# A change to a kernel

A Trainium2 kernel in raw Bass. Each change is traced through the code before it is run; then its result is given, and at the end why.

## The inputs

From the reference program:

~~~python
D_MODEL = 2048
BATCH = 1
SEQ = 256
DEPTH = 1
N_META = 16
BLOCK = 128
PAD = BLOCK - N_META
EPS = 1e-6
NEG = -1e30
FOX_HEADS = 8
FOX_HEAD_DIM = D_MODEL // 16
FOX_WIDTH = FOX_HEADS * FOX_HEAD_DIM
CONV_CH = D_MODEL // 2
CONV_K = 3
GLA_HEADS = 4
GLA_DK = D_MODEL // 16
GLA_DV = D_MODEL // 8
GLA_RANK = 16
GLA_TAU = 16.0
D_FF = D_MODEL * 11 // 4
MLP_CONV_K = 3
SPLIT_SIZES = (FOX_WIDTH, FOX_WIDTH, FOX_WIDTH, FOX_HEADS,
               CONV_CH, CONV_CH, CONV_CH,
               GLA_HEADS * GLA_DK, GLA_HEADS * GLA_DK, GLA_HEADS * GLA_DV, GLA_HEADS * GLA_DV, GLA_RANK,
               D_MODEL, D_MODEL, D_MODEL)
N_IN = sum(SPLIT_SIZES)
SPLIT_POINTS = tuple(sum(SPLIT_SIZES[:i + 1]) for i in range(len(SPLIT_SIZES) - 1))
FOX_F_START = 3 * FOX_WIDTH
kernel_name = 'hybrid_fox_shortconv_gla_block'
_drawn_inputs = setup_inputs
def setup_inputs(seed: int = 0) -> dict:
    key = jax.random.key(seed)
    ks = jax.random.split(key, 20)
    def nrm(k, shape, scale):
        return jax.random.normal(k, shape, jnp.float32) * scale
    w_in = nrm(ks[3], (DEPTH, D_MODEL, N_IN), D_MODEL ** -0.5)
    w_in = w_in.at[:, :, FOX_F_START:FOX_F_START + FOX_HEADS].multiply(0.1)
    return {
        'x': nrm(ks[0], (BATCH, SEQ, D_MODEL), 1.0),
        'meta_tokens': nrm(ks[1], (N_META, D_MODEL), 1.0),
        'norm1_g': 1.0 + nrm(ks[2], (DEPTH, D_MODEL), 0.1),
        'w_in': w_in,
        'fox_b_f': 3.0 + nrm(ks[4], (DEPTH, FOX_HEADS), 0.1),
        'gate_b': nrm(ks[5], (DEPTH, 3 * D_MODEL), 0.01),
        'conv_w': nrm(ks[6], (DEPTH, CONV_K, CONV_CH), CONV_K ** -0.5),
        'gla_w_g2': nrm(ks[7], (DEPTH, GLA_RANK, GLA_HEADS * GLA_DK), GLA_RANK ** -0.5),
        'gla_b_g': nrm(ks[8], (DEPTH, GLA_HEADS * GLA_DK), 0.1),
        'gla_norm_g': 1.0 + nrm(ks[9], (DEPTH, GLA_HEADS * GLA_DV), 0.1),
        'w_a_o': nrm(ks[10], (DEPTH, FOX_WIDTH, D_MODEL), FOX_WIDTH ** -0.5),
        'w_b_o': nrm(ks[11], (DEPTH, CONV_CH, D_MODEL), CONV_CH ** -0.5),
        'w_c_o': nrm(ks[12], (DEPTH, GLA_HEADS * GLA_DV, D_MODEL), (GLA_HEADS * GLA_DV) ** -0.5),
        'w_o': nrm(ks[13], (DEPTH, D_MODEL, D_MODEL), D_MODEL ** -0.5),
        'norm2_g': 1.0 + nrm(ks[14], (DEPTH, D_MODEL), 0.1),
        'w_up': nrm(ks[15], (DEPTH, D_MODEL, 2 * D_FF), D_MODEL ** -0.5),
        'mlp_conv_w': nrm(ks[16], (DEPTH, MLP_CONV_K, 2 * D_FF), MLP_CONV_K ** -0.5),
        'w_down': nrm(ks[17], (DEPTH, D_FF, D_MODEL), D_FF ** -0.5),
        'final_norm_g': 1.0 + nrm(ks[18], (D_MODEL,), 0.1),
    }
def setup_inputs(seed=0):
    import zlib
    import numpy as np
    out = dict(_drawn_inputs(seed))
    spreads = {}
    factors = {'fox_b_f': 50.656, 'gate_b': 24.155, 'gla_b_g': 4.522}
    for name, (base, spread) in spreads.items():
        noise = np.random.default_rng([zlib.crc32(name.encode()), seed]).standard_normal(out[name].shape)
        drawn = base * np.exp(spread * noise) if base else spread * noise
        out[name] = __import__('jax').numpy.asarray(drawn.astype(out[name].dtype))
    for name, factor in factors.items():
        out[name] = (out[name] * factor).astype(out[name].dtype)
    return out
~~~

## The kernel

This version passes the check below. Parts that the changes do not touch are left out, as marked.

~~~python
from contextlib import ExitStack
import concourse.bass as bass
from concourse import mybir
ALU = mybir.AluOpType
ACT = mybir.ActivationFunctionType
F32 = mybir.dt.float32
F32R = mybir.dt.float32r
AX_X = mybir.AxisListType.X
P = 128
EPS = 1e-6
NEG = -1e30
SLOTS = 4
# ... lines 13 to 15 left out
DCOLS = 512
# ... lines 17 to 40 left out
def hybrid_layer(nc, x, meta_tokens, norm1_g, w_in, fox_b_f, gate_b, conv_w, gla_w_g2, gla_b_g,
                 gla_norm_g, w_a_o, w_b_o, w_c_o, w_o, norm2_g, w_up, mlp_conv_w, w_down,
                 final_norm_g, out):
    _, SEQ, D = x.shape
    META = meta_tokens.shape[0]
    T = META + SEQ
# ... lines 47 to 51 left out
    GH = GK // P
    GV = w_c_o.shape[1]
# ... lines 54 to 66 left out
    DV = GV // GH
    assert META == 2 * SB and SEQ == 2 * P and FW == CH == GV == 8 * P and DV == 2 * P and CONV_K == 3
# ... lines 69 to 75 left out
    GLA_Q = SC_H + CH
    GLA_K = GLA_Q + GK
    GLA_V = GLA_K + GK
    GLA_R = GLA_V + GV
    GLA_LR = GLA_R + GV
    GATES = GLA_LR + RANK
    NWC, XC = 32, 256
    BR = Phase(None, GH, [4] * 9, double=(3,))
    GT = Phase(BR, D // COLS, [4, 4, 4, 3, 3])
# ... lines 85 to 90 stand in the diff
    SCQ, MXQ = 12, 24
    FS = T // 2
    NCV = CONV_K * CH // P
    GT_SET = tuple(BR_SET[s] + BR.trips * BR_PER[s] for s in range(2))
    WO_SET = tuple(GT_SET[s] + GT.trips * 3 for s in range(2))
    UP_SET = tuple(WO_SET[s] + WO.trips for s in range(2))
    DN_SET = tuple(UP_SET[s] + UP.trips for s in range(2))
    with ExitStack() as ctx:
        def sem(name):
            return ctx.enter_context(nc.semaphore(name))
        keep = ExitStack()
        def sb(name, shape, dt=F32, scope=None):
            return (scope or keep).enter_context(nc.sbuf_tensor(name, shape, dt))
        ps = ctx.enter_context(nc.psum_tensor("ps", [P, 8, 512], F32))
        AUX = [ps[:, 4 + b, :] for b in range(4)]
# ... lines 106 to 117 left out
        ident = sb("ident", [P, P])
# ... lines 119 to 154 left out
        brt = ExitStack()
        ball = sb("ball", [P, GH, T], F32, brt)
        crow = sb("crow", [FH, T], F32, brt)
        crow_dram = nc.dram_tensor("crow_dram", [FH, T], F32, kind="Internal").ap()
        ctok = sb("ctok", [P, 2, FH], F32, brt)
        ctok0 = sb("ctok0", [QM, FH], F32, brt)
        blockd = sb("blockd", [P, T], F32, brt)
        every = sb("every", [P, P + SB], F32, brt)
        lmask = sb("lmask", [P, NA + NB], F32, brt)
        fv = sb("fv", [P, 2, T], F32, brt)
        fk = sb("fk", [P, 2, T], F32, brt)
        fq = sb("fq", [P, 2, T], F32, brt)
# ... lines 167 to 173 stand in the diff
        pinv = sb("pinv", [P, 2, 3], F32, brt)
        gates = ExitStack()
        bh = sb("bh", [P, T], F32, gates)
        eb = sb("eb", [P, T], F32, gates)
        gates.close()
        cmask = sb("cmask", [P, 2, 432], F32, brt)
        kd = sb("kd", [P, META + P], F32, brt)
        qe = sb("qe", [P, T], F32, brt)
        kdtok = sb("kdtok", [P, P], F32, brt)
        kdtok0 = sb("kdtok0", [META, P], F32, brt)
        gvt = sb("gvt", [P, 2, DV], F32, brt)
        gvt0 = sb("gvt0", [META, DV], F32, brt)
        att = sb("att", [P, T], F32, brt)
# ... lines 187 to 192 stand in the diff
        tri = sb("tri", [P, NTRI], F32, early)
        ql = sb("ql", [P, LV, T], F32, early)
        kl = sb("kl", [P, LV, T], F32, early)
        lprod = kl[:].rearrange("p l t -> p (l t)")[:, 0:NA + NB]
        early.close()
        late = ExitStack()
        sc = sb("sc", [P, 2, 432], F32, late)
        pt = sb("pt", [P, 2, 384], F32, late)
        pt0 = sb("pt0", [META, 2, NQ], F32, late)
# ... lines 202 to 204 left out
        brt.close()
# ... lines 206 to 212 left out
        gtt.close()
        br_out.close()
        upt = ExitStack()
        act_h = sb("act_h", [P, FT, SEQ], F32R, upt)
        act_l = sb("act_l", [P, FT, SEQ], F32R, upt)
        uu = sb("uu", [P, 2, NQ], F32, upt)
        yg = sb("yg", [P, 2, SEQ], F32, upt)
        yu = sb("yu", [P, 2, SEQ], F32, upt)
        h2b = sb("h2b", [P, 4, SEQ], F32, upt)
# ... lines 222 to 228 stand in the diff
        sq3 = sb("sq3", [P, 2, DCOLS])
        ysq = sb("ysq", [P, 2, NG + 1])
        ysum = sb("ysum", [P, 2, 2])
        landed = [sem(f"landed{s}") for s in range(SLOTS)]
        hi_ready = sem("hi_ready")
        lo_ready = sem("lo_ready")
        panel_used = sem("panel_used")
        set_free = [sem("set0_free"), sem("set1_free")]
        vec = sem("vec")
# ... lines 238 to 249 left out
            sem(n) for n in ("msum_ps", "stat_inv", "stat_root", "diag_ready", "rs1_ps", "rs1_ready"))
        sel_ready = sem("sel_ready")
        xg_hi, xg_lo = sem("xg_hi"), sem("xg_lo")
        narrow_ps, nrw_ready, f_abs = sem("narrow_ps"), sem("nrw_ready"), sem("f_abs")
        z_ps, z_abs, z_min, z_exp, z_log, f_log = (sem(n) for n in ("z_ps", "z_abs", "z_min", "z_exp", "z_log", "f_log"))
        gate_ready = sem("gate_ready")
        b_ready = sem("b_ready")
        c_ready, ctok_ps, ctok_copied = sem("c_ready"), sem("ctok_ps"), sem("ctok_copied")
        bh_ready, eb_ready = sem("bh_ready"), sem("eb_ready")
# ... lines 259 to 270 stand in the diff
        h2_hi, h2_lo, h2_squared, h2sq_sum = (sem(n) for n in ("h2_hi", "h2_lo", "h2_squared", "h2sq_sum"))
        r2_ps, r2_step, r2_inv, r2_root = sem("r2_ps"), sem("r2_step"), sem("r2_inv"), sem("r2_root")
        gate_conv, gate_silu, act_full, act_hi, act_lo = (sem(n) for n in ("gate_conv", "gate_silu", "act_full", "act_hi_ok", "act_lo_ok"))
        gf_in, h2b_ready, h2t_in, y_squared, y_gained = (sem(n) for n in ("gf_in", "h2b_ready", "h2t_in", "y_squared", "y_gained"))
        fst_inv, fst_root, fst_ready, y_scaled, y_scaled_act, y_out = (
            sem(n) for n in ("fst_inv", "fst_root", "fst_ready", "y_scaled", "y_scaled_act", "y_out"))
        last_ps, last_sum, last_squared, most_ps, most_sum = (sem(n) for n in ("last_ps", "last_sum", "last_squared", "most_ps", "most_sum"))
        def panel(buf, s):
            return buf[:, s, :].rearrange("p (j n) -> p j n", j=KJ)
        def wide(buf, s):
            return buf[:, s, :].rearrange("p (j n) -> p j n", n=DCOLS)
        def store(eng, g, b):
            eng.dma_start(out[0, b * P:(b + 1) * P, g * DCOLS:(g + 1) * DCOLS], ybuf[:, g, b, :]).then_inc(y_out, 16)
# ... lines 284 to 295 left out
        def _(sp):
            def load_input(c):
                cols = slice(c * KJ * P, (c + 1) * KJ * P)
# ... lines 299 to 349 left out
            for i in range(DN.trips):
                for q in range(DN.n):
# ... lines 352 to 356 left out
                    sp.dma_start(wide(raw, s), w_down[0, k0 * P:(k0 + DK) * P, g * DCOLS:(g + 1) * DCOLS]
                                 .rearrange("(j p) n -> p j n", p=P)).then_inc(landed[s], 16)
                    if i == 0 and q == SLOTS:
                        sp.wait_ge(set_free[1], DN_SET[1])
# ... lines 361 to 366 left out
        def _(pool):
            nc.gpsimd.memset(ident[:], 0.0).then_inc(const_set, 1)
            pool.wait_ge(const_set, 1)
            nc.gpsimd.affine_select(out=ident[:], in_=ident[:], compare_op=ALU.not_equal, fill=1.0, base=0,
# ... lines 371 to 403 left out
            nc.gpsimd.tensor_tensor(nws[:], nw[:], g1[:].unsqueeze(2).broadcast_to([P, KT, NWC]), ALU.mult).then_inc(narrow_ok, 1)
            pool.wait_ge(c_ready, 1)
            nc.gpsimd.dma_start(crow_dram, crow[:]).then_inc(crow_out, 16)
            pool.wait_ge(crow_out, 16)
            pool.wait_ge(ctok_copied, 1)
            for i in range(BR.trips):
                if i > 0:
                    pool.wait_ge(cmask_ready, i)
# ... lines 412 to 417 stand in the diff
                for h in range(2):
                    for rows, at, keys, own in parts:
                        ins = nc.gpsimd.tensor_scalar(cmask[0:rows, h, at:at + keys], crep[0:rows, h, 0:keys], -1.0,
                                                      own[0:rows, 2 * i + h:2 * i + h + 1], ALU.mult, ALU.add)
                ins.then_inc(cmask_step, 1)
                pool.wait_ge(cmask_step, i + 1)
                for h in range(2):
                    for rows, at, keys, base in ((P, META + P, P, 0), (P, T + META, P, 0), (QM, T + META + P, META, Q0)):
# ... lines 426 to 428 left out
                ins.then_inc(cmask_ready, 1)
            for g in range(NG):
                pool.wait_ge(h2b_ready, 4 * g + 4)
                for b in range(2):
                    for fb in range(P // BLK):
                        for tb in range(P // BLK):
                            at = b * P + tb * BLK
                            rows = ybuf[tb * BLK:(tb + 1) * BLK, g, b, :].rearrange("p (n f) -> p n f", f=P)
                            nc.gpsimd.dma_start(rows[:, :, fb * BLK:(fb + 1) * BLK],
                                                h2b[fb * BLK:(fb + 1) * BLK, :, at:at + BLK]).then_inc(h2t_in, 16)
            pool.wait_ge(gf_in, 16)
            for g in range(NG - 1):
                pool.wait_ge(y_squared, 2 * g + 2)
                nc.gpsimd.tensor_tensor(ybuf[:, g], ybuf[:, g], gf[:, g].unsqueeze(1).broadcast_to([P, 2, DCOLS]),
                                        ALU.mult).then_inc(y_gained, 1)
        @block.scalar
        def _(act):
            def round_panel(ph, i, q):
# ... lines 447 to 449 left out
                nc.scalar.copy(hi[:, s, :], raw[:, s, :]).then_inc(hi_ready, 1)
# ... lines 451 to 456 left out
            nc.scalar.copy(g1[:], ps[:, 2, 0:KT]).then_inc(g1_ok, 1)
# ... lines 458 to 462 left out
            def copy_input(pair):
                act.wait_ge(xt_ps, pair + 1)
                nc.scalar.copy(hT[:, 2 * pair:2 * pair + 2, META:T], AUX[pair % 4].rearrange("p (k t) -> p k t", k=2)
# ... lines 466 to 481 left out
            def first_branch(q):
# ... lines 483 to 487 left out
                if q == 5:
                    act.wait_ge(par_t, 1)
                    nc.scalar.copy(par[:, N2:], AUX[0][:, N2:NPAR])
                    nc.scalar.copy(cvw[:].rearrange("p k a -> p (k a)"), AUX[0][:, NPAR:NPAR + NCV])
                    nc.scalar.copy(mcw[:].rearrange("p k a -> p (k a)"), AUX[0][:, NPAR + NCV:NPAR + NCV + CONV_K * 2 * FT]
# ... lines 493 to 512 left out
            def mixers(i, q):
# ... lines 514 to 518 left out
                    nc.scalar.activation(eb[:], bh[:], ACT.Exp).then_inc(eb_ready, 1)
                if q == 3:
                    act.wait_ge(tri_sub, i + 1)
                    nc.scalar.activation(tri[:], tri[:], ACT.Exp).then_inc(tri_exp, 1)
                if q == 4:
                    act.wait_ge(off_sub, i + 1)
                    nc.scalar.activation(ql[:, :, META:T], ql[:, :, META:T], ACT.Abs)
                    nc.scalar.activation(ql[:, LV - 1, 0:META], ql[:, LV - 1, 0:META], ACT.Abs).then_inc(off_abs, 1)
                    nc.scalar.activation(kd[:], kd[:], ACT.Exp, scale=-1.0)
# ... lines 528 to 556 stand in the diff
                    act.wait_ge(ctok_ps, 1)
                    nc.scalar.copy(ctok[:].rearrange("p b h -> p (b h)"), AUX[3][:, 0:2 * FH])
                    nc.scalar.copy(ctok0[:], AUX[3][0:QM, 2 * FH:3 * FH]).then_inc(ctok_copied, 1)
                if q in (22, 23):
                    h = q - 22
                    act.wait_ge(smax_ready, i * 2 + (h + 1))
                    for rows, a, b, t in ((P, 0, T, 0), (P, T, T + META + P, 1), (QM, T + META + P, 432, 2)):
                        ins = nc.scalar.activation(sc[0:rows, h, a:b], sc[0:rows, h, a:b], ACT.Exp,
                                                   bias=nmax[0:rows, h, t:t + 1], accum_out=psum_row[0:rows, h, t:t + 1])
# ... lines 566 to 569 left out
                if q == 27:
                    act.wait_ge(pt_ps, i + 1)
                    for h in range(2):
                        nc.scalar.copy(pt[:, h, :], AUX[h][:, 0:384])
                        ins = nc.scalar.copy(pt0[:, h, :], AUX[2 + h][0:META, 0:NQ])
                    ins.then_inc(pt_copied, 1)
                if q == 28:
                    act.wait_ge(oc_full, i + 1)
                    nc.scalar.copy(bo_h[:, 2, bass.ds(i * 2, 2), :], sil[:]).then_inc(oc_hi, 1)
                if q == 30:
                    act.wait_ge(pv_ps, i + 1)
                    nc.scalar.copy(bo_h[:, 0, bass.ds(i * 2, 2), :], ps[:, 5:8:2, Q0:T]).then_inc(oa_hi, 1)
            for i in range(BR.trips):
                for q in range(BR.n):
# ... lines 584 to 591 left out
                    if q == SCQ - 1:
                        act.wait_ge(ob_full, i + 1)
                        nc.scalar.copy(bo_h[:, 1, bass.ds(i * 2, 2), :], cy).then_inc(ob_hi, 1)
            def gate_trip(i, first):
                for q in range(GT.n):
# ... lines 597 to 601 left out
                    if q in (3, 7, 11):
                        g = q // 4
                        act.wait_ge(set_free[g % 2], i * 3 + (GT_SET[g % 2] + (1 + g // 2)))
# ... lines 605 to 608 left out
                    if q == GT.n - 1:
                        act.wait_ge(mix_full, i + 1)
                        nc.scalar.copy(mix_h[:, bass.ds(i * 2, 2), :], mixf[:]).then_inc(mix_hi, 1)
# ... lines 612 to 614 left out
            with act.Fori(0, WO.trips) as i:
                for q in range(WO.n):
                    round_panel(WO, i, q + LOOK)
                    if q % 4 == 3:
                        pair = q // 4
                        act.wait_ge(set_free[pair], i + (WO_SET[pair] + 1))
# ... lines 621 to 626 left out
            def up_trip(i, first):
                for q in range(UP.n):
# ... lines 629 to 635 left out
                    if q == UP.n - 1:
                        act.wait_ge(act_full, i + 1)
                        nc.scalar.copy(act_h[:, bass.ds(i * 2, 2), :], yu[:]).then_inc(act_hi, 1)
# ... lines 639 to 641 left out
            def down_trip(i):
                for q in range(DN.n):
# ... lines 644 to 648 left out
                    if q % DQ == DQ - 1 and g < NG - 1:
                        for b in range(2):
                            act.wait_ge(set_free[g % 2], DN_SET[g % 2] + 2 * (g // 2) + b + 1)
# ... lines 652 to 655 left out
            def square_last(b, part):
                act.wait_ge(last_sum, b + part + 1)
                cols = slice(0, DCOLS) if b == 0 else slice(part * HC, (part + 1) * HC)
# ... lines 659 to 681 left out
        def _(dve):
# ... lines 683 to 713 left out
            def evacuate(dst, ph, i, q, st, n, a=0):
                pair_done(ph, i, q)
                r = rs1[:, a:a + n].unsqueeze(1).broadcast_to([P, 2, n])
                nc.vector.tensor_tensor(dst, pset(st, n), r, ALU.mult).then_inc(set_free[st], 1)
# ... lines 718 to 720 left out
            nc.vector.tensor_reduce(fsel[:], ident[:].rearrange("p (j r) -> p r j", r=NWC)[:, 0:FH, :], AX_X, ALU.add).then_inc(sel_ready, 1)
            nc.vector.tensor_reduce(msel[:], ident[:].rearrange("p (c m) -> p m c", m=META), AX_X, ALU.add).then_inc(sel_ready, 1)
# ... lines 723 to 746 left out
            def first_branch(q):
# ... lines 748 to 754 left out
                if q == 3:
# ... lines 756 to 764 left out
                    nc.vector.tensor_scalar(diag[:, 0:META], ident[:, 0:META], sst[:, 2, 2:3], None, ALU.mult)
                    for b in range(2):
                        ins = nc.vector.tensor_scalar(diag[:, META + b * P:META + (b + 1) * P], ident[:], sst[:, 2, b:b + 1], None, ALU.mult)
# ... lines 768 to 797 left out
            def mixers(i, q):
# ... lines 799 to 807 left out
                if q == 3:
                    for n, level in enumerate(LEVELS):
                        a = 0 if level == META // 2 else META
                        own = bh[:, a:T].rearrange("p (i t) -> p i t", t=2 * level)
                        nc.vector.tensor_tensor(ql[:, n, a:T].rearrange("p (i t) -> p i t", t=2 * level), own,
                                                own[:, :, level - 1:level].broadcast_to([P, (T - a) // (2 * level), 2 * level]),
                                                ALU.subtract)
                    nc.vector.tensor_scalar(kd[:, 0:META], bh[:, 0:META], bh[:, META - 1:META], None, ALU.subtract)
                    nc.vector.tensor_scalar(kd[:, META:META + P], bh[:, META:META + P], bh[:, META + P - 1:META + P], None,
                                            ALU.subtract).then_inc(off_sub, 1)
                if q == 5:
                    dve.wait_ge(set_free[0], i * BR_PER[0] + (BR_SET[0] + 2))
                    dve.wait_ge(off_exp, i + 1)
                    nc.vector.tensor_tensor(kd[:], kd[:], gqk[:, 1, 0:META + P], ALU.mult).then_inc(kd_ready, 1)
# ... lines 822 to 837 left out
                    for r in ((0, 1), (2, 3, 4), (5, 6, 7))[q - 6]:
                        ins = nc.vector.tensor_tensor(tri_r(r), tri_r(r), k16[:, :, r:r + 1].broadcast_to([P, NSB, SB - r]), ALU.mult)
                    if q == 8:
                        link(ins)
                if q in (9, 10, 11):
                    if q == 9:
                        linked(0)
                    for r in ((0, 1), (2, 3, 4), (5, 6, 7))[q - 9]:
# ... lines 846 to 856 stand in the diff
                    link(nc.vector.tensor_tensor(lprod[:, 0:2 * P], lprod[:, 0:2 * P], lprod[:, NA + 2 * P:NA + 4 * P], ALU.add))
# ... lines 858 to 864 stand in the diff
                    nc.vector.tensor_tensor(att[:, 0:META], att[:, 0:META], lprod[:, 3 * P:NA], ALU.add)
                    nc.vector.tensor_tensor(att[:, META:T], att[:, META:T], lprod[:, 0:2 * P], ALU.add).then_inc(att_ready, 1)
                    dve.wait_ge(st0_ready, i + 1)
# ... lines 868 to 882 stand in the diff
                    link(nc.vector.tensor_tensor(on, on, rstd[:, 0:NQ].unsqueeze(1).broadcast_to([P, 2, NQ]), ALU.mult))
                if q in (21, 22):
                    h = q - 21
                    S = AUX[1 + 2 * h]
                    dve.wait_ge(score_ps, i * 2 + (h + 1))
                    dve.wait_ge(cmask_ready, i + 1)
                    nc.vector.tensor_tensor(sc[:, h, 0:T + META + P], S[:, 0:T + META + P], cmask[:, h, 0:T + META + P], ALU.add)
                    link(nc.vector.tensor_tensor(sc[0:QM, h, T + META + P:432], S[0:QM, T + META + P:432],
# ... lines 891 to 895 left out
                if q == 24:
# ... lines 897 to 904 left out
                    dve.wait_ge(set_free[1], i * BR_PER[1] + (BR_SET[1] + 4))
# ... lines 906 to 922 left out
                if q == 3:
                    pair_done(BR, i, q + SCQ)
                    nc.vector.tensor_tensor(gqk[:, 1, :], ps[:, 1, 0:T], rs1[:], ALU.mult)
                    nc.vector.scalar_tensor_tensor(out=gqk[:, 0, Q0:T], in0=ps[:, 0, Q0:T], scalar=float(P) ** -0.5, in1=rs1[:, Q0:T],
                                                   op0=ALU.mult, op1=ALU.mult).then_inc(set_free[0], 1)
                if q == 19:
                    pair_done(BR, i, q + SCQ)
                    nc.vector.scalar_tensor_tensor(out=fq[:, :, Q0:T], in0=pset(0, NQ), scalar=float(P) ** -0.5,
# ... lines 931 to 936 stand in the diff
                if q == (3 if i else 4):
                    evacuate(cc, BR, i, 3, 0, NC, C0)
                if q == 7:
                    evacuate(ch, BR, i, 7, 1, NC, C0)
                if q == 8:
                    dve.wait_ge(set_free[1], i * BR_PER[1] + (BR_SET[1] + 1))
                    dve.wait_ge(set_free[0], i * BR_PER[0] + (BR_SET[0] + 1))
                    link(nc.vector.tensor_tensor(cc, cc, ch, ALU.mult))
# ... lines 945 to 978 left out
            def gate_trip(i, first):
                if not first:
                    trip(1)
                for q in range(GT.n):
# ... lines 983 to 988 left out
                    if q == 13:
                        dve.wait_ge(gate_ready, i * 3 + 1)
                        pair_done(GT, i, q)
                        nc.vector.tensor_tensor(mixf[:], pset(1, NQ), gate[:, 0], ALU.mult).then_inc(set_free[1], 1)
                    if q == 15:
                        dve.wait_ge(gate_ready, i * 3 + 2)
                        dve.wait_ge(set_free[1], i * 3 + (GT_SET[1] + 2))
                        pair_done(GT, i, q)
                        nc.vector.tensor_tensor(mixt[:], pset(0, NQ), gate[:, 1], ALU.mult).then_inc(set_free[0], 1)
                        dve.wait_ge(gate_ready, i * 3 + 3)
                        dve.wait_ge(set_free[0], i * 3 + (GT_SET[0] + 3))
                        link(nc.vector.tensor_tensor(mixf[:], mixf[:], mixt[:], ALU.add))
                        linked(0 if first else i)
                    if q == 17:
                        pair_done(GT, i, q)
                        nc.vector.tensor_tensor(mixt[:], pset(1, NQ), gate[:, 2], ALU.mult).then_inc(set_free[1], 1)
                        dve.wait_ge(set_free[1], i * 3 + (GT_SET[1] + 3))
# ... lines 1006 to 1017 left out
            with dve.Fori(0, WO.trips) as i:
                for q in range(WO.n):
                    split_panel(WO, i, q + LOOK)
                    if q % 4 == 3:
# ... lines 1022 to 1024 left out
                        nc.vector.tensor_tensor(hT[:, at, Q0:T], hT[:, at, Q0:T], pset(pair, NQ), ALU.add).then_inc(set_free[pair], 1)
# ... lines 1026 to 1036 left out
            def up_trip(i, first, group=None):
                trip(5)
                for q in range(UP.n):
                    if group is not None and q < 4:
                        if group == 0:
                            dve.wait_ge(set_free[0], UP_SET[0])
                            dve.wait_ge(set_free[1], UP_SET[1])
# ... lines 1044 to 1062 left out
                    if q % 4 == 3:
# ... lines 1064 to 1066 left out
                        nc.vector.tensor_tensor(uu[:], pset(half, NQ), rstd[:, 0:NQ].unsqueeze(1).broadcast_to([P, 2, NQ]),
                                                ALU.mult).then_inc(set_free[half], 1)
                        dve.wait_ge(set_free[half], i + (UP_SET[half] + 1))
                        for k in range(CONV_K):
                            for n in range(2):
                                tap = mcw[:, k, bass.ds(i * 2 + (half * FT + n), 1)]
                                if k == 0:
                                    ins = nc.vector.tensor_scalar(y[:, n, :], uu[:, n, 0:SEQ], tap, None, ALU.mult)
                                else:
                                    ins = nc.vector.scalar_tensor_tensor(out=y[:, n, :], in0=uu[:, n, k:k + SEQ], scalar=tap,
# ... lines 1077 to 1094 left out
            def down_trip(i):
                for q in range(DN.n):
                    if not (i == DN.trips - 1 and q + LOOK >= DN.n):
                        split_panel(DN, i, q + LOOK)
                    if q % DQ == DQ - 1:
# ... lines 1100 to 1104 left out
                        for b in range(2):
                            nc.vector.tensor_tensor(ybuf[:, g, b, :], ybuf[:, g, b, :], ps[:, 2 * (g % 2) + b, :],
                                                    ALU.add).then_inc(set_free[g % 2], 1)
            for i in range(DN.trips):
                down_trip(i)
            def add_last(b, part):
                dve.wait_ge(last_ps, b + part + 1)
                cols = slice(0, DCOLS) if b == 0 else slice(part * HC, (part + 1) * HC)
                own = ybuf[:, NG - 1, b, cols]
                acc = ps[:, 2 * ((NG - 1) % 2) + b, :] if b == 0 else AUX[part][:, 0:HC]
                nc.vector.tensor_tensor(own, own, acc, ALU.add).then_inc(last_sum, 1)
            def add_most():
                dve.wait_ge(most_ps, 1)
                own = ybuf[:, NG - 1, 1, :]
                nc.vector.tensor_tensor(own, own, ps[:, 2 * ((NG - 1) % 2) + 1, :], ALU.add).then_inc(most_sum, 1)
# ... lines 1120 to 1165 left out
        def _(pe):
# ... lines 1167 to 1185 left out
            def keep_warm(n, bank):
                for _ in range(n):
                    nc.tensor.matmul(ps[:, bank, 0:P], ident[:], ident[:], start=True, stop=True)
            keep_warm(8, 3)
            def input_chunk(c):
                pe.wait_ge(x_in[c], 16)
                for pair in (2 * c, 2 * c + 1):
                    if pair >= 4:
                        pe.wait_ge(xt_copied, pair - 3)
                    for n in range(2):
                        cols = slice((2 * pair + n) * P, (2 * pair + n + 1) * P)
                        for b in range(2):
                            ins = nc.tensor.transpose(AUX[pair % 4][:, n * SEQ + b * P:n * SEQ + (b + 1) * P], xb[:, b, cols], ident[:])
# ... lines 1199 to 1201 left out
            nc.tensor.transpose(ps[:, 2, 0:KT], prow[0:KT, 4, :], ident[0:KT, 0:KT]).then_inc(g1_ps, 1)
            pe.wait_ge(xa_in, 16)
            for n in range(2):
                ins = nc.tensor.transpose(ps[:, 1, n * P:(n + 1) * P], xa[:, n * P:(n + 1) * P], ident[:])
# ... lines 1206 to 1212 left out
            def first_branch(q):
                if q == 4:
                    pe.wait_ge(par_in, 128)
                    pe.wait_ge(xt_copied, KT // 2)
                    nc.tensor.transpose(AUX[0][:, 0:NPAR], prow[0:NPAR, 0, :], ident[0:NPAR, 0:NPAR])
                    nc.tensor.transpose(AUX[0][:, NPAR:NPAR + NCV], prow[0:NCV, 1, :], ident[0:NCV, 0:NCV])
                    for k in range(CONV_K):
                        at = NPAR + NCV + k * 2 * FT
                        ins = nc.tensor.transpose(AUX[0][:, at:at + 2 * FT], prow[0:2 * FT, 2 + k, :], ident[0:2 * FT, 0:2 * FT])
# ... lines 1222 to 1230 left out
                                                   start=k == 0, stop=k == KT // 4 - 1, tile_position=(0, NWC * j))
                    ins.then_inc(narrow_ps, 1)
                if q == 6:
                    pe.wait_ge(nrw_ready, 1)
                    pe.wait_ge(wg2_in, 64)
                    pe.wait_ge(rs1_ready, 1)
                    pe.wait_ge(set_free[0], 1)
                    for n in range(2):
                        nc.tensor.matmul(ZB[n][0:FH, T:T + FS], fsel[:], nrw[:, n * FS:(n + 1) * FS], start=True, stop=True)
# ... lines 1240 to 1250 stand in the diff
                            tok = META + c * P
                            w = P - skip
                            nc.tensor.matmul(AUX[bank][:, at + c * w:at + (c + 1) * w], kl[:, n, tok:tok + P],
# ... lines 1254 to 1270 stand in the diff
                    pe.wait_ge(tri_ready, i + 1)
                    for r in range(SB):
                        ins = nc.tensor.matmul(subs(AUX[0][:, 0:T])[:, :, r:SB], every[:, SB - r:SB - r + P], tri_r(r),
                                               start=(r == 0), stop=(r == SB - 1))
                    ins.then_inc(tri_ps, 1)
                    nc.tensor.matmul(AUX[2][:, 0:DV], kdtok[:], gvt[:, 0, :], start=True, stop=True).then_inc(st1_ps, 1)
            def gla_output(i):
                pe.wait_ge(st1_ready, i + 1)
                pe.wait_ge(att_ready, i + 1)
                pe.wait_ge(qe_ready, i + 1)
                for e in range(2):
                    o = AUX[1 + 2 * e]
                    cols = slice(e * P, (e + 1) * P)
                    ins = nc.tensor.matmul(o[:, 0:META], gvt0[:, cols], att[0:META, 0:META], start=True, stop=True)
                    for c in range(2):
                        tok = slice(META + c * P, META + (c + 1) * P)
                        nc.tensor.matmul(o[:, tok], gvt[:, c, cols], att[:, tok], start=True, stop=False)
                        ins = nc.tensor.matmul(o[:, tok], state[:, c, cols], qe[:, tok], start=False, stop=True)
                ins.then_inc(go_ps, 1)
# ... lines 1290 to 1296 stand in the diff
                    nc.tensor.matmul(S[:, T:T + META + P], fq[:, h, META:META + P], fk[:, h, 0:META + P], start=True, stop=True)
                    nc.tensor.matmul(S[0:QM, T + META + P:432], fq[:, h, Q0:META], fk[:, h, 0:META], start=True,
                                     stop=True).then_inc(score_ps, 1)
            def fox_rows():
                pe.wait_ge(c_ready, 1)
                pe.wait_ge(z_abs, 1)
                pe.wait_ge(z_min, 1)
                for c in range(2):
                    nc.tensor.transpose(AUX[3][:, c * FH:(c + 1) * FH], crow[:, META + c * P:META + (c + 1) * P], ident[0:FH, 0:FH])
                nc.tensor.transpose(AUX[3][0:QM, 2 * FH:3 * FH], crow[:, Q0:META], ident[0:FH, 0:FH]).then_inc(ctok_ps, 1)
            def fox_transposes(i):
                pe.wait_ge(p_ready, i * 2 + 2)
                for h in range(2):
                    for n, at in enumerate((T + META, META, META + P)):
                        nc.tensor.transpose(AUX[h][:, n * P:(n + 1) * P], sc[:, h, at:at + P], ident[:])
                for h in range(2):
                    nc.tensor.transpose(AUX[2 + h][0:META, QM:QM + P], sc[:, h, T:T + META], ident[:])
                    nc.tensor.transpose(AUX[2 + h][0:META, QM + P:NQ], sc[:, h, 0:META], ident[:])
                    ins = nc.tensor.transpose(AUX[2 + h][0:META, 0:QM], sc[0:QM, h, T + META + P:432], ident[0:QM, 0:QM])
# ... lines 1316 to 1344 stand in the diff
                if q == 29:
                    fox_output(i)
                if i == 0 and q == 4:
                    fox_rows()
            window = [(C0, NC), (C0, NC), (Q0, NQ)] + [(0, T)] * 4 + [(Q0, NQ)] * 2
            for i in range(BR.trips):
                for q in range(BR.n):
                    pair = q // 4
                    st = (0, 1, 2, 0, 1, 0, 1, 0, 1)[pair]
                    before = (0, 0, 0, 1, 1, 2, 2, 3, 3)[pair]
                    if q % 4 == 0 and pair != 2 and i + before > 0:
                        pe.wait_ge(set_free[st], i * BR_PER[st] + (BR_SET[st] + before))
# ... lines 1357 to 1374 left out
            def gate_trip(i, first):
                for q in range(GT.n):
# ... lines 1377 to 1386 left out
                    if kq == 0:
                        pe.wait_ge(set_free[st], i * 3 + (GT_SET[st] + before))
# ... lines 1389 to 1396 left out
            with pe.Fori(0, WO.trips) as i:
                for q in range(WO.n):
                    st, kq = q // 4, q % 4
                    if kq == 0:
                        pe.wait_ge(set_free[st], i + WO_SET[st])
# ... lines 1402 to 1404 left out
            def up_trip(i, first):
                for q in range(UP.n):
                    st, kq = q // 4, q % 4
                    if kq == 0:
                        pe.wait_ge(set_free[st], i + UP_SET[st])
# ... lines 1410 to 1418 left out
            def down_rows(i, q, b, last=False):
                s, st = DN.slot(q), (i * 2 + q // DQ) % 2
                for j in range(DK):
                    kt = (q % DQ) * DK + j
                    w_hi, w_lo = wide(hi, s)[:, j, :], wide(lo, s)[:, j, :]
                    acc, tok = ps[:, 2 * st + b, :], slice(b * P, (b + 1) * P)
# ... lines 1425 to 1429 left out
            def last_columns(part):
                s, cols, tok = DN.slot(DN.n - 1), slice(part * HC, (part + 1) * HC), slice(P, 2 * P)
                acc = AUX[part][:, 0:HC]
# ... lines 1433 to 1439 left out
            def down_trip(i):
                for q in range(DN.n - SLOTS if i == DN.trips - 1 else DN.n):
                    g, kq = 2 * i + q // DQ, q % DQ
                    st = g % 2
                    if kq == 0:
                        pe.wait_ge(set_free[st], DN_SET[st] + 2 * (g // 2))
# ... lines 1446 to 1479 left out
~~~

## The check

Each version is built for the chip and then run in the instruction-level simulator with its race detector on. The run must end, and the outputs must be finite and agree with the reference within bounds. A version can fail by a data race, a semaphore race, a deadlock, NaN or inf, wrong values, a read of memory that it has not written, or a refusal by the build. The simulator fills memory that was never written with NaN and refuses most reads of bytes that still belong to an earlier tile.

## Change 1, to the kernel above

~~~diff
--- before.py
+++ after.py
@@ -85,6 +85,8 @@
     WO = Phase(GT, D // COLS // 2, [4, 4])
     UP = Phase(WO, DFF // COLS, [4, 4])
     DN = Phase(UP, D // DCOLS // 2, [4] * 11)
+    BLK = 32
+    VTOK_DMAS = (P // BLK) * (1 + P // BLK)
     DK = KJ * COLS // DCOLS
     DQ = FT // DK
     BR_SET, BR_PER = (0, 0), (4, 4)
@@ -167,7 +169,8 @@
         gqk = sb("gqk", [P, 2, T], F32, brt)
         gv = sb("gv", [P, 2, T], F32, brt)
         crep = sb("crep", [P, 2, T], F32, brt)
-        vtok = sb("vtok", [P, 2, 2, P], F32, brt)
+        fvm = sb("fvm", [P, 2, BLK], F32, brt)
+        vtok = sb("vtok", [P, 4, P], F32, brt)
         vtok0 = sb("vtok0", [META, 2, P], F32, brt)
         nmax = sb("nmax", [P, 2, 3], F32, brt)
         psum_row = sb("psum_row", [P, 2, 3], F32, brt)
@@ -187,6 +190,7 @@
         state = sb("state", [P, 2, DV], F32, brt)
         cc, ch = fv[:, :, 0:NC], fk[:, :, 0:NC]
         gr = gv[:, :, 0:NQ]
+        fvb = gv[:].rearrange("p h t -> p (h t)")[:, 0:2 * SEQ].rearrange("p (h t) -> p h t", h=2)
         on = cy = gqk[:, :, 0:NQ]
         early = ExitStack()
         NTRI = NSB * (SB * (SB + 1) // 2)
@@ -222,7 +226,7 @@
         upt.close()
         xn_scope.close()
         NG = D // DCOLS
-        BLK, HC = 32, DCOLS // 2
+        HC = DCOLS // 2
         H2T_DMAS = 2 * (P // BLK) ** 2
         ybuf = hT[:].rearrange("p k t -> p (k t)")[:, 0:NG * 2 * DCOLS].rearrange("p (g b n) -> p g b n", g=NG, b=2)
         gf = sb("gf", [P, NG, DCOLS])
@@ -259,12 +263,12 @@
         tri_sub, off_sub, tri_exp, off_exp = sem("tri_sub"), sem("off_sub"), sem("tri_exp"), sem("off_exp")
         off_abs, off_masked = sem("off_abs"), sem("off_masked")
         kd_ready, off_ready, tri_ready, qe_ready = sem("kd_ready"), sem("off_ready"), sem("tri_ready"), sem("qe_ready")
-        kd_ps, kdtok_ready, gv_ps, gvt_ready = sem("kd_ps"), sem("kdtok_ready"), sem("gv_ps"), sem("gvt_ready")
+        kdtok_ready, gv_ps, gvt_ready = sem("kdtok_ready"), sem("gv_ps"), sem("gvt_ready")
         off_ps, tri_ps, st0_ps, st1_ps = sem("off_ps"), sem("tri_ps"), sem("st0_ps"), sem("st1_ps")
         st0_ready, st1_ready, att_ready, go_ps, go_copied = (sem(n) for n in ("st0_ready", "st1_ready", "att_ready", "go_ps", "go_copied"))
         gsq_sum = sem("gsq_sum")
         gstat_ps, gstat_inv, gstat_root = sem("gstat_ps"), sem("gstat_inv"), sem("gstat_root")
-        crow_out, crep_in, cmask_step, cmask_ready, vt_ps, vtok_ready, score_ps = sem("crow_out"), sem("crep_in"), sem("cmask_step"), sem("cmask_ready"), sem("vt_ps"), sem("vtok_ready"), sem("score_ps")
+        crow_out, crep_in, cmask_step, cmask_ready, fvb_ready, vtok_in, score_ps = sem("crow_out"), sem("crep_in"), sem("cmask_step"), sem("cmask_ready"), sem("fvb_ready"), sem("vtok_in"), sem("score_ps")
         smax_ready, p_exp, p_ready, pt_ps, pt_copied, pv_ps = (sem(n) for n in ("smax_ready", "p_exp", "p_ready", "pt_ps", "pt_copied", "pv_ps"))
         r_neg, r_exp, oc_full, oc_hi, oa_hi, oa_lo, ob_full, ob_hi, bo_lo = (sem(n) for n in ("r_neg", "r_exp", "oc_full", "oc_hi", "oa_hi", "oa_lo", "ob_full", "ob_hi", "bo_lo"))
         mix_full, mix_hi, mix_lo = sem("mix_full"), sem("mix_hi"), sem("mix_lo")
@@ -412,6 +416,16 @@
                     pool.wait_ge(smax_ready, 2 * i)
                 for h in range(2):
                     nc.gpsimd.dma_start(crep[:, h, :], crow_dram[2 * i + h].partition_broadcast(P)).then_inc(crep_in, 16)
+                pool.wait_ge(fvb_ready, i + 1)
+                if i > 0:
+                    pool.wait_ge(pv_ps, i)
+                for fb in range(P // BLK):
+                    own = slice(fb * BLK, (fb + 1) * BLK)
+                    nc.gpsimd.dma_start(vtok0[:, :, own], fvm[fb * BLK:fb * BLK + META, :, :]).then_inc(vtok_in, 16)
+                    for tb in range(P // BLK):
+                        nc.gpsimd.dma_start(vtok[tb * BLK:(tb + 1) * BLK, :, own],
+                                            fvb[own].rearrange("p h (c t) -> p (h c) t", c=2)[:, :, tb * BLK:(tb + 1) * BLK]
+                                            ).then_inc(vtok_in, 16)
                 pool.wait_ge(crep_in, 32 * (i + 1))
                 pool.wait_ge(st1_ready, i + 1)
                 parts = ((P, 0, T, ctok[:, 1, :]), (P, T, META + P, ctok[:, 0, :]), (QM, T + META + P, META, ctok0[:]))
@@ -528,29 +542,24 @@
                     act.wait_ge(off_abs, i + 1)
                     nc.scalar.activation(ql[:, :, META:T], ql[:, :, META:T], ACT.Exp, scale=-1.0)
                     nc.scalar.activation(ql[:, LV - 1, 0:META], ql[:, LV - 1, 0:META], ACT.Exp, scale=-1.0).then_inc(off_exp, 1)
-                if q == 8:
-                    act.wait_ge(kd_ps, i + 1)
+                if q == 10:
+                    act.wait_ge(gv_ps, i + 1)
                     nc.scalar.copy(kdtok0[:], AUX[0][0:META, 0:P])
                     nc.scalar.copy(kdtok[:], AUX[0][:, P:2 * P]).then_inc(kdtok_ready, 1)
-                if q == 11:
-                    act.wait_ge(gv_ps, i + 1)
-                    nc.scalar.copy(gvt[:].rearrange("p c v -> p (c v)"), AUX[2][:, 0:2 * DV])
-                    nc.scalar.copy(gvt0[:], AUX[3][0:META, 0:DV]).then_inc(gvt_ready, 1)
-                if q == 13:
+                if q == 10:
+                    nc.scalar.copy(gvt[:].rearrange("p c v -> p (c v)"), AUX[3][:, 0:2 * DV])
+                    nc.scalar.copy(gvt0[:], AUX[0][0:META, 2 * P:2 * P + DV]).then_inc(gvt_ready, 1)
+                if q == 14:
                     act.wait_ge(st0_ps, i + 1)
                     nc.scalar.copy(state[:, 0, :], AUX[3][:, 0:DV]).then_inc(st0_ready, 1)
-                if q == 15:
+                if q == 16:
                     act.wait_ge(go_ps, i + 1)
                     nc.scalar.activation(osq[:], ps[:, 5:8:2, Q0:T], ACT.Square)
                     for e in range(2):
                         ins = nc.scalar.activation(on[:, e, :], AUX[1 + 2 * e][:, Q0:T], ACT.Copy,
                                                    scale=par[:, bass.ds(i * 2 + (GN + e), 1)])
                     ins.then_inc(go_copied, 1)
-                if q == 17:
-                    act.wait_ge(vt_ps, i + 1)
-                    nc.scalar.copy(vtok[:].rearrange("p c h d -> p (c h d)"), AUX[2])
-                    nc.scalar.copy(vtok0[:].rearrange("p h d -> p (h d)"), AUX[1][0:META, 0:2 * P]).then_inc(vtok_ready, 1)
-                if q == 19:
+                if q == 21:
                     act.wait_ge(gstat_inv, i + 1)
                     nc.scalar.activation(rstd[:, 0:NQ], rinv[:, 0:NQ], ACT.Sqrt).then_inc(gstat_root, 1)
                 if i == 0 and q == 5:
@@ -846,11 +855,11 @@
                         ins = nc.vector.tensor_tensor(tri_r(r), tri_r(r), q16[:, :, r:SB], ALU.mult)
                     if q == 11:
                         ins.then_inc(tri_ready, 1)
-                if q == 9:
+                if q == 10:
                     dve.wait_ge(off_ps, i + 1)
                     nc.vector.tensor_tensor(lprod[:, 0:NA], AUX[1][:, 0:NA], lmask[:, 0:NA], ALU.mult)
                     nc.vector.tensor_tensor(lprod[:, NA:NA + NB], AUX[2], lmask[:, NA:NA + NB], ALU.mult).then_inc(off_masked, 1)
-                if q == 10:
+                if q == 11:
                     dve.wait_ge(off_masked, i + 1)
                     link(nc.vector.tensor_tensor(lprod[:, 0:2 * P], lprod[:, 0:2 * P], lprod[:, NA:NA + 2 * P], ALU.add))
                     linked(0)
@@ -858,7 +867,14 @@
                     linked(0)
                     right = lprod[:, 0:2 * P].rearrange("p (c t) -> p c t", c=2)[:, :, 64:]
                     link(nc.vector.tensor_tensor(right, right, lprod[:, 2 * P:3 * P].rearrange("p (c t) -> p c t", c=2), ALU.add))
-                if q == 13:
+                if q == 12:
+                    dve.wait_ge(set_free[0], i * BR_PER[0] + (BR_SET[0] + 3))
+                    dve.wait_ge(gv_ps, i + 1)
+                    for h in range(2):
+                        nc.vector.transpose(out=fvm[:, h, :], in_=fv[:, h, 0:BLK])
+                        ins = nc.vector.transpose(out=fvb[:, h, :], in_=fv[:, h, META:T])
+                    ins.then_inc(fvb_ready, 1)
+                if q == 14:
                     dve.wait_ge(tri_ps, i + 1)
                     link(nc.vector.tensor_tensor(att[:], AUX[0][:, 0:T], blockd[:], ALU.mult))
                     linked(0)
@@ -868,15 +884,15 @@
                     dve.wait_ge(st1_ps, i + 1)
                     nc.vector.scalar_tensor_tensor(out=state[:, 1, :], in0=state[:, 0, :], scalar=eb[:, META + P - 1:META + P],
                                                    in1=AUX[2][:, 0:DV], op0=ALU.mult, op1=ALU.add).then_inc(st1_ready, 1)
-                if q == 16:
+                if q == 17:
                     dve.wait_ge(go_copied, i + 1)
                     nc.vector.tensor_tensor(osq[:, 0, :], osq[:, 0, :], osq[:, 1, :], ALU.add).then_inc(gsq_sum, 1)
-                if q == 18:
+                if q == 21:
                     dve.wait_ge(gstat_ps, i + 1)
                     link(nc.vector.tensor_scalar(var[:, 0:NQ], AUX[0][:, 0:NQ], 1.0 / DV, EPS, ALU.mult, ALU.add))
                     linked(0)
                     nc.vector.reciprocal(rinv[:, 0:NQ], var[:, 0:NQ]).then_inc(gstat_inv, 1)
-                if q == 20:
+                if q == 23:
                     dve.wait_ge(gstat_root, i + 1)
                     root_step(0, NQ)
                     dve.wait_ge(go_copied, i + 1)
@@ -931,6 +947,8 @@
                                                    in1=rs1[:, Q0:T].unsqueeze(1).broadcast_to([P, 2, NQ]),
                                                    op0=ALU.mult, op1=ALU.mult).then_inc(set_free[0], 1)
                 if q in (7, 11, 15, 23):
+                    if q == 23:
+                        dve.wait_ge(vtok_in, (i + 1) * VTOK_DMAS * 16)
                     dst, a, n = {7: (gv[:], 0, T), 11: (fv[:], 0, T), 15: (fk[:], 0, T), 23: (gr, Q0, NQ)}[q]
                     evacuate(dst, BR, i, q + SCQ, (q // 4) % 2, n, a)
             def conv_branch(i, q):
@@ -1240,11 +1258,10 @@
                     for g in range(GH):
                         nc.tensor.matmul(ZB[g][:, 0:T], wg2[:, g * P:(g + 1) * P], nrw[:], start=True, stop=True).then_inc(z_ps, 1)
             def gla_state_parts(i, q):
-                if q == 7:
+                if q == 9:
                     pe.wait_ge(kd_ready, i + 1)
                     nc.tensor.transpose(AUX[0][0:META, 0:P], kd[:, 0:META], ident[:])
-                    nc.tensor.transpose(AUX[0][:, P:2 * P], kd[:, META:META + P], ident[:]).then_inc(kd_ps, 1)
-                if q == 8:
+                    nc.tensor.transpose(AUX[0][:, P:2 * P], kd[:, META:META + P], ident[:])
                     pe.wait_ge(off_ready, i + 1)
                     for n, bank, at, skip in ((1, 1, 0, 0), (0, 1, 2 * P, 64), (2, 2, 0, 0), (3, 2, 2 * P, 0)):
                         for c in range(2):
@@ -1254,17 +1271,16 @@
                                              ql[:, n, tok + skip:tok + P], start=True, stop=True)
                     nc.tensor.matmul(AUX[1][:, 3 * P:NA], kl[:, LV - 1, 0:P], ql[:, LV - 1, 0:META], start=True,
                                      stop=True).then_inc(off_ps, 1)
-                if q == 10:
-                    pe.wait_ge(off_masked, i + 1)
                     pe.wait_ge(ctok_copied, 1)
                     pe.wait_ge(set_free[1], i * BR_PER[1] + (BR_SET[1] + 2))
                     for e in range(2):
                         for c in range(2):
-                            nc.tensor.transpose(AUX[2][:, c * DV + e * P:c * DV + (e + 1) * P],
+                            nc.tensor.transpose(AUX[3][:, c * DV + e * P:c * DV + (e + 1) * P],
                                                 gv[:, e, META + c * P:META + (c + 1) * P], ident[:])
-                        ins = nc.tensor.transpose(AUX[3][0:META, e * P:(e + 1) * P], gv[:, e, 0:META], ident[:])
+                        ins = nc.tensor.transpose(AUX[0][0:META, (2 + e) * P:(3 + e) * P], gv[:, e, 0:META], ident[:])
                     ins.then_inc(gv_ps, 1)
-                if q == 12:
+                if q == 13:
+                    pe.wait_ge(off_masked, i + 1)
                     pe.wait_ge(kdtok_ready, i + 1)
                     pe.wait_ge(gvt_ready, i + 1)
                     nc.tensor.matmul(AUX[3][:, 0:DV], kdtok0[:], gvt0[:], start=True, stop=True).then_inc(st0_ps, 1)
@@ -1290,7 +1306,7 @@
             def fox_scores(i):
                 pe.wait_ge(set_free[0], i * BR_PER[0] + (BR_SET[0] + 4))
                 pe.wait_ge(set_free[1], i * BR_PER[1] + (BR_SET[1] + 3))
-                pe.wait_ge(vtok_ready, i + 1)
+                pe.wait_ge(go_copied, i + 1)
                 for h in range(2):
                     S = AUX[1 + 2 * h]
                     nc.tensor.matmul(S[:, 0:T], fq[:, h, META + P:T], fk[:, h, 0:T], start=True, stop=True)
@@ -1316,29 +1332,20 @@
                 ins.then_inc(pt_ps, 1)
             def fox_output(i):
                 pe.wait_ge(pt_copied, i + 1)
+                pe.wait_ge(vtok_in, (i + 1) * VTOK_DMAS * 16)
                 for h in range(2):
                     o = AUX[1 + 2 * h]
                     nc.tensor.matmul(o[:, Q0:T], vtok0[:, h, :], pt0[:, h, :], start=True, stop=False)
-                    nc.tensor.matmul(o[:, META:T], vtok[:, 0, h, :], pt[:, h, 0:2 * P], start=False, stop=False)
-                    ins = nc.tensor.matmul(o[:, META + P:T], vtok[:, 1, h, :], pt[:, h, 2 * P:3 * P], start=False, stop=True)
+                    nc.tensor.matmul(o[:, META:T], vtok[:, 2 * h, :], pt[:, h, 0:2 * P], start=False, stop=False)
+                    ins = nc.tensor.matmul(o[:, META + P:T], vtok[:, 2 * h + 1, :], pt[:, h, 2 * P:3 * P], start=False, stop=True)
                 ins.then_inc(pv_ps, 1)
             def mixers(i, q):
                 gla_state_parts(i, q)
-                if q == 14:
+                if q == 15:
                     gla_output(i)
-                if q == 17:
+                if q == 20:
                     pe.wait_ge(gsq_sum, i + 1)
                     nc.tensor.matmul(AUX[0][:, 0:NQ], ones[:], osq[:, 0, :], start=True, stop=True).then_inc(gstat_ps, 1)
-                if q == 16:
-                    pe.wait_ge(go_copied, i + 1)
-                    pe.wait_ge(set_free[0], i * BR_PER[0] + (BR_SET[0] + 3))
-                    for h in range(2):
-                        for c in range(2):
-                            nc.tensor.transpose(AUX[2][:, (2 * c + h) * P:(2 * c + h + 1) * P],
-                                                fv[:, h, META + c * P:META + (c + 1) * P], ident[:])
-                        ins = nc.tensor.transpose(AUX[1][0:META, h * P:(h + 1) * P], fv[:, h, 0:META], ident[:])
-                    ins.then_inc(vt_ps, 1)
-                if q == 20:
                     fox_scores(i)
                 if q == 26:
                     fox_transposes(i)
~~~

### Trace

1. The diff, hunk by hunk.
- `BLK = 32` moves up, and `VTOK_DMAS = (P // BLK) * (1 + P // BLK)` is new.
- `fvm` [P,2,32] is new. `vtok` becomes [P,4,P], the same bytes as before.
- `fvb` is a [P,2,256] view over the first 512 floats of `gv`.
- The later `BLK` goes, and `HC` stays.
- Semaphores `kd_ps`, `vt_ps` and `vtok_ready` go; `fvb_ready` and `vtok_in` come, one fewer in total.
- Pool gains 20 DMAs per trip into `vtok0` and `vtok`.
- Scalar: kdtok and gvt copies both move to q 10, the gvt copies with new banks, st0 to 14, go to 16, the vtok copy is gone, the root moves to 21.
- Vector: off mask to 10, its sums to 11, transposes at 12, att to 14, gsq to 17, gstat to 21, the `on` scaling to 23. The `gr` evacuation waits on `vtok_in`.
- PE: kd, off and gv work merge at q 9, st0/tri/st1 move to 13, output to 15, gstat joins the scores at 20, the fv transposes are gone, and `fox_output` waits on `vtok_in`.

2. Does the data land at the right indices? VectorE transposes 32×32 blocks independently, as the Trainium skill's VectorE page says. So `fvb[fb*32+t, h, k*32+f]` = `fv[fb*32+f, h, 16+k*32+t]`. The view `"p h (c t) -> p (h c) t"` has strides 256 and 128, so h and c merge with step 128. The DMA at (fb, tb) puts `fvb[fb*32+t, h, c*128+tb*32+f]` into `vtok[tb*32+t, 2h+c, fb*32+f]`, which is `fv[fb*32+f, h, 16+c*128+tb*32+t]`: token c·128+tb·32+t, feature fb·32+f. `fox_output` uses `vtok[:, 2 * h, :]` for c=0 and `2 * h + 1` for c=1. For `vtok0`, rows fb·32..+16 of `fvm` are tokens 0..15, shape [16,2,32] on both sides. Values agree. The printed h2b DMAs read transposed blocks in the same layout.

3. Is every source byte written? `evacuate` for `11: (fv[:], 0, T)` fills all 272 columns; `fv[:, h, 0:BLK]` reads 0..31 and `META:T` reads 16..271. `vtok0` is [16,2,128], filled by four 32-column pieces; `vtok` by 16 pieces of [32,4,32]. Partitions start at multiples of 32, and dim 0 alone carries them. Nothing is left unwritten.

4. Count of `vtok_in`: per trip 4·(1+4) = 20 DMAs, 320. The waits are 320, 640, 960 and 1280 for i = 0..3. The skill's DMA page warns that DMAs in flight sharing a semaphore can fill each other's count. Can trip i+1 fill trip i's? Its DMAs need `fvb_ready` i+2 and `pv_ps` i+1. PE increments `pv_ps` to i+1 only after its own wait for (i+1)·320, and the vector engine's wait at q 23 stands before its next increment of `fvb_ready`. Only the full sum of one trip can meet each wait.

5. Is the alias of `gv` safe? Writers and readers in order: evacuation q 7 (`set_free[1]` +2), PE transposes at q 9, `gv_ps`, then vector q 12 with `dve.wait_ge(gv_ps, i + 1)`. `set_free[0]` +3 covers fv: set 0 is freed by cc, gqk, fv, fq, so 3 is fv. The DMAs then read `fvb` and `fvm`; the next write is `gr` at q 23, behind `dve.wait_ge(vtok_in, (i + 1) * VTOK_DMAS * 16)`. The same wait protects `fvm`, the next trip's gv, and fv's reuse as cc, since Pool issues those DMAs only after its wait for `fvb_ready`, which follows the vector engine's reads of fv. `fvb_ready` rides on the fourth transpose; the queue is strict FIFO. Closed.

6. WAR on `vtok`/`vtok0`: Pool has `pool.wait_ge(pv_ps, i)` for i > 0. At i = 1 it waits for 1, after `fox_output(0)`, which read both. Fine.

7. PSUM bank 4 (AUX[0]) at q 9: kd in columns 0..255, gv0 in (2+e)·128, that is 256..511, inside 512. These transposes accumulate nothing. Is anything still reading the bank? The trip before read it in the pt copies, and PE waited `pt_copied`; this trip's earlier vector reads of it come before `kd_ready`, for which PE waits here. Scalar reads kdtok and gvt0 after `gv_ps`, the last of these PE writes, so the lost `kd_ps` is covered. The next write is the tri group at q 13, columns 0..271, which overlap gvt0; `gvt_ready` and `kdtok_ready` are both waited there.

8. Bank 7 (AUX[3]) now takes gv at q 9, 512 columns. Prior user at i = 0: ctok, closed by `ctok_copied`. At i > 0: `fox_output(i-1)`, read by scalar in `oa_hi` at q 30 and by a vector line left out. PE waits `kd_ready`, which comes from the vector engine after `off_exp`, a scalar instruction of trip i behind q 30. The vector queue is behind its own read as well. The next write, st0, waits `gvt_ready`.

9. Banks 5 and 6 hold off products. The vector engine reads them at q 10 after `off_ps`, while PE is writing banks 7 and 4: different banks, no collision. `off_masked` moved to q 13; the next writes of bank 6 (st1) and bank 5 (output, q 15) both follow it. Bank 7's st0 read is ordered by `st0_ready`, then `st1_ready`.

10. q 20: gstat writes bank 4. Its last reader is att at vector q 14, before `gsq_sum`. Scores write banks 5 and 7; the readers were scalar's osq and `on`, closed by the new `go_copied` wait. The vector read of gstat in bank 4 at q 21 precedes `smax_ready`, which feeds Exp and then `p_ready`, before the pt transposes.

11. Deadlock? Chain: PE 9 needs vector 5 to 7 and scalar 4; vector 10, 12 and scalar 10 need PE 9; PE 13 needs scalar 10, vector 11; scalar 14 needs PE 13; vector 14 needs scalar 14; PE 15 needs vector 14; vector 17 needs scalar 16; PE 20 needs vector 17 and fq at 19; vector 21 needs PE 20; scalar 21 needs vector 21; vector 23 needs scalar 21. Pool needs `fvb_ready` (12) before cmask, which the vector engine wants at 21. Vector 23 needs DMAs held by `pv_ps` i, from the trip before (its q 29, ahead of this point). No cycle.

12. The `on` scaling now sits at 23, after the score blocks whose left-out lines probably held a `linked`. Its consumer appears to be in lines not printed. `link` still increments there, and the `set_free[1]` +4 wait at q 24 stands in front of the part using `gr`. Whether a `linked` comes first is not visible; the forecast cannot rest on it, though it is the soft spot.

13. Space grows by 256 bytes per partition in `brt`; the total cannot be formed. VectorE transpose operands are SBUF fp32, multiples of 32. `own` is rebound in Pool's later `for`, after its last use as a slice.

14. Weighing: no fault found in printed lines. The riskiest new access is `fvb` over `gv`, closed on one side by the `gv_ps` wait and on the other by the `vtok_in` wait before `gr`. The remaining doubt is the unseen q 24 order. A pass is expected.

Verdict before the run: it passes the check (chance of passing: 83 in 100).

### Result

The version passed the check. It also gave the right result on a Trainium2 chip.

## Why change 1 passed

A near version failed with a data race:

~~~text
PsumBankConflict: PSUM bank conflict (core 0): PE WRITE(ps) and the earlier Activation READ(ps) both use PSUM bank 4, partitions 0-31, and nothing orders them: the earlier instruction is Activation instruction #82 and engine PE is only synchronized with Activation instructions through #77.
Prior Instruction I-1475 : ACT TensorCopy out=[dt.float32@kdtok_set:[[128, 128], [1, 128]]] in=[dt.float32@ps_set+2176:[[4096, 128], [1, 128]]]  update:S[kdtok_ready]++1
[cut]
~~~

From that version to this one:

~~~diff
--- before.py
+++ after.py
@@ -264,5 +264,5 @@
         off_abs, off_masked = sem("off_abs"), sem("off_masked")
         kd_ready, off_ready, tri_ready, qe_ready = sem("kd_ready"), sem("off_ready"), sem("tri_ready"), sem("qe_ready")
-        kd_ps, kdtok_ready, gv_ps, gvt_ready = sem("kd_ps"), sem("kdtok_ready"), sem("gv_ps"), sem("gvt_ready")
+        kdtok_ready, gv_ps, gvt_ready = sem("kdtok_ready"), sem("gv_ps"), sem("gvt_ready")
         off_ps, tri_ps, st0_ps, st1_ps = sem("off_ps"), sem("tri_ps"), sem("st0_ps"), sem("st1_ps")
         st0_ready, st1_ready, att_ready, go_ps, go_copied = (sem(n) for n in ("st0_ready", "st1_ready", "att_ready", "go_ps", "go_copied"))
@@ -544,9 +544,8 @@
                     nc.scalar.activation(ql[:, LV - 1, 0:META], ql[:, LV - 1, 0:META], ACT.Exp, scale=-1.0).then_inc(off_exp, 1)
                 if q == 10:
-                    act.wait_ge(kd_ps, i + 1)
+                    act.wait_ge(gv_ps, i + 1)
                     nc.scalar.copy(kdtok0[:], AUX[0][0:META, 0:P])
                     nc.scalar.copy(kdtok[:], AUX[0][:, P:2 * P]).then_inc(kdtok_ready, 1)
-                if q == 11:
-                    act.wait_ge(gv_ps, i + 1)
+                if q == 10:
                     nc.scalar.copy(gvt[:].rearrange("p c v -> p (c v)"), AUX[3][:, 0:2 * DV])
                     nc.scalar.copy(gvt0[:], AUX[0][0:META, 2 * P:2 * P + DV]).then_inc(gvt_ready, 1)
@@ -1263,5 +1262,5 @@
                     pe.wait_ge(kd_ready, i + 1)
                     nc.tensor.transpose(AUX[0][0:META, 0:P], kd[:, 0:META], ident[:])
-                    nc.tensor.transpose(AUX[0][:, P:2 * P], kd[:, META:META + P], ident[:]).then_inc(kd_ps, 1)
+                    nc.tensor.transpose(AUX[0][:, P:2 * P], kd[:, META:META + P], ident[:])
                     pe.wait_ge(off_ready, i + 1)
                     for n, bank, at, skip in ((1, 1, 0, 0), (0, 1, 2 * P, 64), (2, 2, 0, 0), (3, 2, 2 * P, 0)):
~~~

The tightest spot is PSUM bank 4. At q 9 PE puts the kd transposes in `AUX[0]` columns 0 to 255 and the `gv[:, e, 0:META]` transposes in columns 256 to 511 of the same bank. Scalar reads both parts. What keeps them apart is `act.wait_ge(gv_ps, i + 1)` before the kdtok copies: `gv_ps` rides on the last transpose of the block, so every q 9 write of bank 4 precedes the first read. The next writer, the tri group at q 13, waits `kdtok_ready` and `gvt_ready`.

The near version waited on `kd_ps`, raised right after the kd transposes. Its message names the read at `ps_set+2176`; 2176 = 4·512 + 128, which is `AUX[0][:, P:2 * P]`, the copy that increments `kdtok_ready`. The PE write is not identified; likely it is a transpose into `AUX[0][0:META, (2 + e) * P:(3 + e) * P]`, which lies in partitions 0-31.

Disjoint columns do not help. The rule, in the message and on the Trainium skill's PSUM page, goes by bank and 32-partition quadrant. That page reports `PSUM_COLLISION` for a TensorE write against a ScalarE read; no chip run of the near version is shown. This version was right there.

The trace in hindsight. Step 7 decided it: it placed kd in columns 0..255 and gv0 in 256..511 of bank 4, and closed the lost `kd_ps` with "Scalar reads kdtok and gvt0 after `gv_ps`, the last of these PE writes". That is the line whose absence raced.



Recounted: 20 DMAs and 320 counts per trip, 256 added bytes per partition, one semaphore fewer.

Step 12 rested on lines left out around q 24; the pass settles for the simulator that the order there holds, and the chip run gave the right result. Step 13 could form no space total; the build settles that. Step 11 took "vector 5 to 7" partly from lines left out; the run ended, so no deadlock.

To carry over. When transposes for two consumers are packed into one PSUM bank, check that the first read of the bank waits on the last write to that bank and quadrant, not only on the write of its own columns, or that the later writes wait on that read.
